# A change to a kernel

A Trainium2 kernel in raw Bass. Each change is traced through the code before it is run; then its result is given, and at the end why.

## The inputs

From the reference program:

~~~python
D_MODEL = 1024
BATCH = 1
SEQ = 512
DEPTH = 2
N_META = 16
POOL_WIDTH = D_MODEL // 2
POOL_WINDOWS = (2, 4, 8, 16)
POOL_GROUPS = len(POOL_WINDOWS)
POOL_GROUP_DIM = POOL_WIDTH // POOL_GROUPS
N_HEADS = 8
QK_NOPE_DIM = 64
QK_ROPE_DIM = 32
QK_HEAD_DIM = QK_NOPE_DIM + QK_ROPE_DIM
V_HEAD_DIM = 64
MLA_WIDTH = N_HEADS * V_HEAD_DIM
KV_LORA_RANK = 256
Q_LORA_RANK = 768
ROPE_THETA = 10000.0
NORM_EPS = 1e-6
Q_BLOCK = 128
MASK_VALUE = -1e30
IN_SPLITS = (POOL_WIDTH, POOL_WIDTH, Q_LORA_RANK, KV_LORA_RANK, QK_ROPE_DIM, MLA_WIDTH, D_MODEL, D_MODEL)
D_IN = sum(IN_SPLITS)
IN_SPLIT_POINTS = tuple(int(v) for v in np.cumsum(IN_SPLITS)[:-1])
DEPTH_2 = 1
N_ATTN_HEADS = 8
SUB_HEAD_DIM = 64
V_HEAD_DIM_2 = 2 * SUB_HEAD_DIM
ATTN_WIDTH = N_ATTN_HEADS * V_HEAD_DIM_2
LAMBDA_BASE = 0.8
LAMBDA_AMP = 0.6
LAMBDA_RATE = 0.3
LRU_WIDTH = 1024
LRU_BLOCKS = 8
LRU_BLOCK_DIM = LRU_WIDTH // LRU_BLOCKS
CONV_WIDTH = 4
CONV_PAD_LEFT = (CONV_WIDTH - 1) // 2
LRU_C = 8.0
def setup_inputs(seed=0):
    out = dict(first_inputs(seed))
    for name, value in second_inputs(seed + 1).items():
        if name != "x":
            out[name + "_2"] = value
    return out
def setup_inputs(seed=0):
    import zlib
    import numpy as np
    out = dict(_drawn_inputs(seed))
    spreads = {}
    factors = {'norm_gain': 3.384,
     'pool_scale': 7.432,
     'q_a_norm_gain': 8.0,
     'kv_a_norm_gain': 8.0,
     'q_norm_gain': 8.0,
     'k_norm_gain': 8.0,
     'b_gates_2': 47.126,
     'q_norm_gain_2': 24.272,
     'k_norm_gain_2': 12.934,
     'attn_subln_gain_2': 109.695,
     'lru_ba_2': 200.0,
     'lru_bi_2': 200.0,
     'norm2_gain_2': 9.779,
     'b_group_router_2': 34.634,
     'b_expert_router_2': 44.8,
     'norm1_gain_2': 3.254,
     'lambda_q1_2': 6.163,
     'lambda_k1_2': 5.797,
     'lambda_k2_2': 5.626,
     'conv_w_2': 27.728,
     'conv_b_2': 64.0,
     'lru_wa_2': 45.512,
     'lru_wi_2': 43.408,
     'lru_lambda_2': 41.824,
     'w_lru_o_2': 8.0}
    for name, (base, spread) in spreads.items():
        noise = np.random.default_rng([zlib.crc32(name.encode()), seed]).standard_normal(out[name].shape)
        drawn = base * np.exp(spread * noise) if base else spread * noise
        out[name] = __import__('jax').numpy.asarray(drawn.astype(out[name].dtype))
    for name, factor in factors.items():
        out[name] = (out[name] * factor).astype(out[name].dtype)
    return out
~~~

## The kernel

This version passes the check below. Parts that the changes do not touch are left out, as marked.

~~~python
import math
from contextlib import ExitStack
import numpy as np
import concourse.bass as bass
from concourse import mybir
from concourse.alu_op_type import AluOpType as ALU
F32 = mybir.dt.float32
I32 = mybir.dt.int32
F32R = mybir.dt.float32r
U32 = mybir.dt.uint32
ACT = mybir.ActivationFunctionType
AX = mybir.AxisListType
P = 128
D = 1024
DC = D // P
SEQ = 512
META = 16
T = META + SEQ
HALF = T // 2
LAYERS = 2
HEADS = 8
NOPE, ROPE, VD = 64, 32, 64
QK = NOPE + ROPE
# ... lines 24 to 26 left out
PG = POOLW // P
# ... lines 28 to 31 left out
PAD = 16
LV = 22
C_U, C_Z, C_Q, C_ROPE, C_ZM, C_GP, C_GM = 0, 512, 1024, 2048, 2080, 2592, 3616
# ... lines 35 to 42 left out
ACCS = 4
# ... lines 44 to 46 left out
K_LT = K_TIE + 16
K_IOTA = K_LT + P
K_TOKEN = K_IOTA + P
# ... lines 50 to 58 left out
SUB = 64
# ... lines 60 to 99 left out
    inv = (10000.0 ** (-(np.arange(0, SUB, 2, dtype=np.float32) / np.float32(SUB)).astype(np.float64)))
# ... lines 101 to 104 left out
class Counts:
# ... lines 106 to 110 left out
        self.layer, self.before = None, {}
    def mark(self, sem, label=None, by=1):
        if self.layer == 0:
            self.before.setdefault(sem.name, self.value.get(sem.name, 0))
        self.value[sem.name] = self.value.get(sem.name, 0) + by
        if label is not None:
            assert (sem.name, label, self.layer) not in self.marks, label
            self.marks[sem.name, label, self.layer] = (self.inside and self.inside[0], self.value[sem.name])
# ... lines 119 to 137 left out
    def at(self, sem, label, back=0):
        if self.known is None:
            return 1
        marks = self.known.marks
        if self.layer is not None and back and self.layer == 0:
            return self.known.before[sem.name]
        if self.layer is not None and (sem.name, label, self.layer) in marks:
            return marks[sem.name, label, self.layer - back][1]
        key = (sem.name, label, None)
        loop, v = marks[key if key in marks else (sem.name, label, LAYERS - 1)]
        return self._value(sem.name, loop, v, back)
# ... lines 149 to 157 left out
def program(nc, a, out, known=None, debug=None):
    n = Counts(known)
    mark, at, now = n.mark, n.at, n.now
    with ExitStack() as ctx:
# ... lines 162 to 171 left out
        hres, hres_split = sb_split("hres", [P, DC, T])
        h, h_split = sb_split("h", [P, DC, T])
        upad, upad_split = sb_split("upad", [P, PG, PAD + T])
        zp, zp_split = sb_split("zp", [P, PG, T])
        latent, latent_split = sb_split("latent", [P, QC + KC, T])
        krope, krope_split = sb_split("krope", [P, 2, T])
        qk, qk_split = sb_split("qk", [P, 2 * HEADS, T])
        v, v_split = sb_split("v", [P, NT, HEADS * VD])
        work, work_split = sb_split("work", [P, DC, T])
        gate = sb("gate", [P, 2, T])
# ... lines 182 to 186 left out
        lv = sb("lv", [P, LV])
# ... lines 188 to 202 left out
        inv = sb("inv", [P, T])
# ... lines 204 to 227 left out
        zp_up = [upad_split[:, g, PAD:] for g in range(PG)]
        zp_low = [zp_split[:, g, :] for g in range(PG)]
        o_up = [qk_split[:, c, :] for c in range(PG)]
        o_low = [o_split[:, c, :] for c in range(PG)]
        m_up = [zp_split[:, c, :] if c < PG else upad_split[:, c - PG, PAD:] for c in range(DC)]
        m_low = [work_split[:, c, :] for c in range(DC)]
# ... lines 234 to 308 left out
        acc = ctx.enter_context(nc.psum_tensor("acc", [P, ACCS, 2, 512], F32))
# ... lines 310 to 312 left out
        act_made = sem("act_made")
        dve_made = sem("dve_made")
        pool_made = sem("pool_made")
# ... lines 316 to 349 left out
        def layer_granules(layer):
# ... lines 351 to 353 left out
            gp, gm = cut("gp", w, C_GP, 256, 4), cut("gm", w, C_GM, 256, 4)
            pup, mup = cut("pup", a["pool_w_up"][layer], 0, 512, 2), cut("mup", a["mla_w_up"][layer], 0, 512, 2)
# ... lines 356 to 386 left out
        COLS2 = {f"{x}{i}": 1024 * j + WIDE * i
                 for j, x in enumerate(("q", "k", "v", "lx", "lg", "ga", "gl")) for i in range(4)}
# ... lines 389 to 401 left out
        for over in ("+",):
            shapes1["gate" + over], shapes1["up" + over] = (0, DC, HID), (1, DC, HID)
            shapes1["down" + over] = (2, HID // P, D)
        background = ([("z", i) for i in range(PG)] + [("pg", i) for i in range(PG)]
# ... lines 406 to 411 stand in the diff
        def gate_uses():
            order = []
            for x in background:
                if x[0] in ("z", "gp"):
                    order.append(x)
            order += [("zm", c) for c in range(PG)] + [("gm", m) for m in range(DC)]
            return {x: i for i, x in enumerate(order)}, order
        gate_no, gate_order = gate_uses()
        def gate_reader(x):
            return {"z": ("zs", x[1]), "gp": ("yp", x[1]), "zm": ("og", x[1]), "gm": ("mg", x[1])}[x[0]]
# ... lines 422 to 434 left out
        JOBS_A = ([(("c", j), f"cq{j // 2}", j % 2) for j in range(QC + KC)]
                  + [(("u", j), f"u{j // 2}", j % 2) for j in range(PG)] + [(("rope", 0), "rope", 0)])
        JOBS_B = ([(("z", j), f"z{j // 2}", j % 2) for j in range(PG)]
                  + [x for m in range(DC) for x in ((("gp", m), f"gp{m // 2}", m % 2), (("yp", m), f"pup{m // 4}", m % 4))])
        JOBS_C = ([(("zm", j), f"zm{j // 2}", j % 2) for j in range(PG)]
# ... lines 440 to 497 left out
        def _(sp):
# ... lines 499 to 501 left out
            sp.wait_ge(pool_made, at(pool_made, "vrows"))
# ... lines 503 to 511 left out
            def load_granule(i, name, src):
                slot = PLACE1[i]
                before = [x for x, place in zip(LAST1[:i], PLACE1) if place == slot]
                if before or n.layer:
                    last = before[-1] if before else [x for x, place in zip(LAST1, PLACE1) if place == slot][-1]
                    sp.wait_ge(psum_filled, at(psum_filled, spent_in(last), back=not before))
# ... lines 518 to 577 left out
            for name in GRANULES2:
# ... lines 579 to 581 left out
                else:
                    last = [x for x, place in zip(LAST1, PLACE1) if place == slot][-1]
                    sp.wait_ge(psum_filled, at(psum_filled, spent_in(last)))
# ... lines 585 to 634 left out
            if debug is not None:
                sp.wait_ge(dve_evacuated, at(dve_evacuated, ("out2", DC - 1)))
                sp.dma_start(debug, hres[:, :, :]).then_inc(stored, 16)
                sp.wait_ge(stored, 16 * QT + 16)
        @block.tensor
        def _(pe):
# ... lines 641 to 659 left out
            def drained():
                last = {x[1].name: x for users in jobs[-ACCS:] for x in users}
                for x in last.values():
# ... lines 663 to 665 left out
                slot = shapes1[name][0]
                pe.wait_ge(w1_loaded[slot], at(w1_loaded[slot], name))
            def product(label, reader, lhs, rhs, rows_=P, at_row=0, before=None):
                dst = accumulator(label, reader)
# ... lines 670 to 675 stand in the diff
                                               start=(k == 0), stop=(k == len(lhs) - 1),
                                               skip_group_check=True)
                done(ins, label)
            def product_split(label, reader, up, low, before=None):
# ... lines 680 to 682 left out
                by = pool_made if jobs_ is JOBS_B else dve_made
                pe.wait_ge(by, at(by, ("wlow",) + label))
                w1, w0 = weight_up(jobs_, j), columns(name, column, ring_split)
                last, rows_ = w1.shape[1] - 1, w1.shape[2]
# ... lines 687 to 692 stand in the diff
                            ins = nc.tensor.matmul(dst[0:rows_, half, 0:HALF], w[:, k, :], x[:, c],
                                                   start=(k == 0 and i == 0), stop=(k == last and i == 2),
                                                   skip_group_check=True)
                done(ins, label)
            def first_products():
                dst = [accumulator(("c", c), act_evacuated) for c in range(2)]
                for k in range(DC):
                    pe.wait_ge(dve_made, at(dve_made, ("hlow", k)))
                    for c in range(2):
                        if k == 0:
                            pe.wait_ge(dve_made, at(dve_made, ("wlow", "c", c)))
                        w1, w0 = weight_up(JOBS_A, c), columns("cq0", c, ring_split)
                        for half in range(2):
                            t = slice(half * HALF, (half + 1) * HALF)
                            for i, (w, x) in enumerate(((w1, h_up[k]), (w1, h_low[k]), (w0, h_up[k]))):
                                ins = nc.tensor.matmul(dst[c][:, half, 0:HALF], w[:, k, :], x[:, t],
                                                       start=(k == 0 and i == 0), stop=(k == DC - 1 and i == 2),
                                                       skip_group_check=True)
# ... lines 711 to 715 left out
            pe.wait_ge(pool_made, at(pool_made, "ones"))
            pe.wait_ge(dve_made, at(dve_made, "blank"))
            dst = accumulator("vecs", dve_evacuated)
            keep_busy(dst[:, 1, :], 7, work[:, 0, 0:512])
# ... lines 720 to 745 left out
            pe.wait_ge(pool_made, at(pool_made, "ones"))
            for n.layer in range(LAYERS):
# ... lines 748 to 760 left out
                for j in range(PG):
                    product_split(("u", j), dve_evacuated, h_up, h_low)
                    if j == 0:
                        pe.wait_ge(pool_made, at(pool_made, "ckv_sum"))
# ... lines 765 to 767 left out
                def unit(j):
# ... lines 769 to 774 left out
                    for k in range(count):
# ... lines 776 to 778 left out
                        if kind == "q":
                            if begins and k % 2 == 0:
                                pe.wait_ge(pool_made, at(pool_made, ("wlow", "qb", k // 2)))
                            w1 = q_up[k // 2][:, k % 2 * 2 * width:(k % 2 + 1) * 2 * width]
                            w0 = weight(f"qb{k // 2}", ring_split)[:, k % 2, :]
                        else:
                            w1, w0 = kv_up[:, k * D:(k + 1) * D], weight("kvb", ring_split)[:, k, :]
                        up, low = cn_up[first + k][:, t0:t0 + nt], cn_low[first + k][:, t0:t0 + nt]
                        for half in range(2):
                            c = slice(half * width, (half + 1) * width)
                            for part, (x, w) in enumerate(((up, w1), (low, w1), (up, w0))):
                                ins = nc.tensor.matmul(dst[0:nt, half, 0:width], x, w[:, c],
                                                       start=(k == 0 and part == 0), stop=(k == count - 1 and part == 2),
                                                       skip_group_check=True)
# ... lines 793 to 836 left out
                def values(pair):
                    hd, i = items[2 * pair]
                    nt = TILES[i][1]
                    pe.wait_ge(act_evacuated, at(act_evacuated, ("t", 2 * pair + 1)))
                    dst = accumulator(("o", pair), act_evacuated)
                    for j in range(i + 1):
                        nk = TILES[j][1]
                        for c in range(2):
                            ins = nc.tensor.matmul(dst[VD * c:VD * c + VD, 0, 0:nt],
                                                   v[0:nk, j, (hd + c) * VD:(hd + c + 1) * VD],
                                                   probsT[c][0:nk, j, 0:nt], start=(j == 0), stop=(j == i),
                                                   skip_group_check=True)
                    done(ins, ("o", pair))
                def back(x):
# ... lines 851 to 853 left out
                    elif kind == "pg":
                        if m == 0:
                            loaded("pg")
                        pe.wait_ge(dve_made, at(dve_made, ("mixed", m)))
                        product(x, dve_evacuated, [weight("pg")[:, m, :]], lambda k: upad[:, m, PAD:])
                    elif kind == "gp":
                        product_split(x, dve_evacuated, h_up, h_low)
                    else:
                        product_split(x, dve_evacuated, zp_up, zp_low,
                                      before=(lambda k: pe.wait_ge(pool_made, at(pool_made, ("zplow", k))))
                                      if m == 0 else None)
                for s in range(STEPS):
                    if s < len(items):
                        scores(s)
                    for x in background_at(s, STEPS):
# ... lines 869 to 878 stand in the diff
                    product_split(("gm", m), dve_evacuated, h_up, h_low)
                    product_split(("ym", m), dve_evacuated, o_up, o_low,
                                  before=(lambda k: pe.wait_ge(dve_made, at(dve_made, ("olow", k))))
                                  if m == 0 else None)
                for m in range(DC):
                    product_split(("out", m), dve_evacuated, m_up, m_low,
                                  before=(lambda k: pe.wait_ge(dve_made, at(dve_made, ("mlow", k))))
                                  if m == 0 else None)
            n.layer = None
            def product2(label, reader, lhs, rhs, before=None):
                dst = accumulator(label, reader)
                for k, w in enumerate(lhs):
                    if before:
                        before(k)
                    ins = nc.tensor.matmul(dst[:, 0, :], w, rhs(k), start=(k == 0), stop=(k == len(lhs) - 1))
                done(ins, label)
            def product3(label, reader, up, low, before=None):
# ... lines 896 to 898 left out
                by = pool_made if i in LOW_BY_POOL else dve_made
                pe.wait_ge(by, at(by, ("wlow",) + label))
                w1, w0 = weight2_up(i), columns2(name, j, ring_split)
                for k in range(DC):
                    if before:
                        before(k)
                    for i, (w, x) in enumerate(((w1, up[k]), (w1, low[k]), (w0, up[k]))):
# ... lines 906 to 912 left out
            def wide_pair(label, reader, name, i, pair, before=None):
# ... lines 914 to 917 left out
                w1, w0 = wide_up(i), weight2(name, ring_split)
                for side in range(2):
                    rows_ = slice((2 * pair + side) * P, (2 * pair + side + 1) * P)
# ... lines 921 to 968 left out
            def lx_passes(step):
                for x in range(passes_to[step], passes_to[step + 1]):
# ... lines 971 to 977 left out
                    w1, w0 = weight2_up(i), columns2(f"lx{c // 2}", c % 2, ring_split)
                    w, moved = ((w1, h2_up), (w1, h2_low), (w0, h2_up))[part]
                    ins = nc.tensor.matmul(lx_at[-1], w[:, k, :], moved[k], start=x == 0, stop=x == LX_PASSES - 1,
                                           skip_group_check=True)
# ... lines 982 to 1024 left out
            def lru(u):
# ... lines 1026 to 1029 left out
                if d == 0:
                    pe.wait_ge(pool_made, at(pool_made, ("conv", c)))
# ... lines 1032 to 1095 left out
            for i in range(QT):
                for j in range(i + 1):
                    lhs = late(K_LT, P) if j == i else ones[:, :]
# ... lines 1099 to 1243 left out
        def _(act):
# ... lines 1245 to 1248 left out
            def flat2(x):
                return x.rearrange("p (a t) -> p a t", a=2)
            for i in range(4):
                act.dma_start(xin[:, i, :], a["x"][0, i * P:(i + 1) * P, :]).then_inc(x_loaded, 16)
            act.dma_start(metain[0:META, :], a["meta_tokens"]).then_inc(x_loaded, 16)
            act.wait_ge(dve_made, at(dve_made, "angles"))
            nc.scalar.activation(sinT, krope[NOPE:QK, 0, :], ACT.Sin).then_inc(act_made, 1)
# ... lines 1256 to 1259 left out
            def squares(c, of, label):
                by = act_evacuated if of in [("x", i) for i in X_BY_ACT] else dve_evacuated
                act.wait_ge(by, at(by, of))
                nc.scalar.activation(latent[:, c, :], hres[:, c, :], ACT.Square).then_inc(squared, 1)
                mark(squared, label)
            def upper(dst, src, label):
                nc.scalar.activation(dst, src, ACT.Copy).then_inc(act_made, 1)
                mark(act_made, label)
            def weights_upper(jobs_, i):
                if i < len(jobs_):
# ... lines 1270 to 1278 left out
                    elif jobs_ is JOBS_A:
                        if n.layer:
                            act.wait_ge(psum_filled, at(psum_filled, ("ym" if i < 2 else "out", DC - 1), back=1))
# ... lines 1282 to 1288 left out
            def weights2_upper(i):
                if i < len(JOBS_2):
# ... lines 1291 to 1293 left out
                    if i < 4:
                        act.wait_ge(psum_filled, at(psum_filled, ("ym" if i < 2 else "out", DC - 1)))
# ... lines 1296 to 1302 left out
            def h_upper(c, of):
# ... lines 1304 to 1306 left out
                nc.scalar.activation(h_up[c], hres[:, c, :], ACT.Copy, scale=vecs[:, g:g + 1]).then_inc(act_made, 1)
# ... lines 1308 to 1327 left out
            for n.layer in range(LAYERS):
# ... lines 1329 to 1337 left out
                for c in range(QC + KC):
# ... lines 1339 to 1342 left out
                    nc.scalar.activation(flat2(latent[:, c, :]), src, ACT.Copy).then_inc(act_evacuated, 1)
# ... lines 1344 to 1385 left out
                def unit_root(j):
# ... lines 1387 to 1390 left out
                    nc.scalar.activation(x, x, ACT.Sqrt, scale=1.0 / QK, bias=small[0:nt, 1:2]).then_inc(act_made, 1)
                    mark(act_made, ("root", kind, i))
                def unit_turned(j):
# ... lines 1394 to 1399 left out
                    nc.scalar.activation((qT if kind == "q" else kT)[0:QK, :, t0:t0 + nt], src, ACT.Copy,
                                         scale=small[0:QK, g:g + 1]).then_inc(act_evacuated, 1)
# ... lines 1402 to 1412 left out
                def gate_free(x):
                    i = gate_no[x]
                    if i >= 2:
                        y = gate_reader(gate_order[i - 2])
                        s_ = dve_evacuated if y[0] in ("z", "yp") else dve_made
                        act.wait_ge(s_, at(s_, y))
                    return gate[:, i % 2, :]
                def back(x):
                    if x[0] in ("z", "gp"):
                        act.wait_ge(dve_evacuated, at(dve_evacuated, x))
                        src, dst = (zp[:, x[1], :], gate_free(x)) if x[0] == "z" else (gate[:, gate_no[x] % 2, :],) * 2
                        nc.scalar.activation(dst, src, ACT.Tanh, scale=0.5).then_inc(act_made, 1)
                        mark(act_made, ("tanh",) + x)
                for s in range(STEPS):
                    if s < len(items):
                        hd, i = items[s]
                        t0, nt = TILES[i]
# ... lines 1430 to 1434 left out
                        nc.scalar.activation(
                            probs[s % 3][0:nt, 0:t0 + nt],
                            acc[0:nt, slot, :, :].rearrange("p a b -> p (a b)")[:, 0:t0 + nt],
                            ACT.Exp, scale=SCALE1, bias=small[0:nt, 2 + s % 3:3 + s % 3],
# ... lines 1439 to 1453 left out
                    if 2 <= s < len(items) + 2:
# ... lines 1455 to 1461 left out
                        ins = nc.scalar.activation(probsT[s % 2][0:META, 0, 0:nt], src[0:META, 0, 0:nt], ACT.Copy)
                        if i:
                            ins = nc.scalar.activation(probsT[s % 2][:, 1:i + 1, 0:nt], src[:, 1:i + 1, 0:nt], ACT.Copy)
                        ins.then_inc(act_evacuated, 1)
                        mark(act_evacuated, ("t", s - 2))
                    for x in background_at(s, STEPS):
                        if x[0] == "pg":
                            act.wait_ge(dve_evacuated, at(dve_evacuated, x))
                            upper(zp_up[x[1]], zp[:, x[1], :], ("zpup", x[1]))
                        else:
                            weights_upper(JOBS_B, job_no[x][1] + 2)
                    if s in (STEPS - 3, STEPS - 2):
                        weights_upper(JOBS_C, 2 * (s - STEPS + 3))
                        weights_upper(JOBS_C, 2 * (s - STEPS + 3) + 1)
                for c in range(PG):
                    act.wait_ge(dve_evacuated, at(dve_evacuated, ("zm", c)))
                    nc.scalar.activation(gate_free(("zm", c)), krope[:, c % 2, :], ACT.Tanh, scale=0.5).then_inc(act_made, 1)
                    mark(act_made, ("tanh", "zm", c))
                    weights_upper(JOBS_C, c + 4)
                for c in range(PG):
                    act.wait_ge(dve_made, at(dve_made, ("og", c)))
                    upper(o_up[c], o[:, c, :], ("oup", c))
                def merged_upper(m):
                    act.wait_ge(dve_made, at(dve_made, ("mg", m)))
                    upper(m_up[m], work[:, m, :], ("mup", m))
                for m in range(DC):
                    act.wait_ge(dve_evacuated, at(dve_evacuated, ("gm", m)))
                    g = gate[:, gate_no["gm", m] % 2, :]
                    nc.scalar.activation(g, g, ACT.Tanh, scale=0.5).then_inc(act_made, 1)
                    mark(act_made, ("tanh", "gm", m))
                    weights_upper(JOBS_C, job_no["gm", m][1] + 4)
                    if m:
                        merged_upper(m - 1)
                    weights_upper(JOBS_C, job_no["ym", m][1] + 4)
# ... lines 1496 to 1498 left out
                for m in range(DC):
                    weights_upper(JOBS_C, job_no["out", m][1] + 4)
                    if here + 1 < LAYERS:
# ... lines 1502 to 1505 left out
                    else:
                        act.wait_ge(dve_evacuated, at(dve_evacuated, ("out", m)))
                        n.layer = None
                        nc.scalar.activation(h2_up[m], xr[:, m, :], ACT.Copy, scale=vec2[:, V_N1 + m:V_N1 + m + 1])\
# ... lines 1510 to 1513 left out
                    if m in (4, 5) and here + 1 < LAYERS:
# ... lines 1515 to 1525 left out
            def evacuated(ins, label):
                ins.then_inc(act_evacuated, 1)
                mark(act_evacuated, label)
            def made(ins, label):
                ins.then_inc(act_made, 1)
                mark(act_made, label)
# ... lines 1532 to 1623 left out
            for c in range(DC + LAG):
# ... lines 1625 to 1627 left out
                if c >= LAG:
# ... lines 1629 to 1631 left out
                    elif i == 0:
                        act.wait_ge(pool_made, at(pool_made, ("conv", DC - 1)))
# ... lines 1634 to 1637 left out
            for c in range(DC):
                act.wait_ge(pool_made, at(pool_made, ("lgs", c)))
# ... lines 1640 to 1812 left out
            act.sem_inc(all_stored, 1)
        @block.vector
        def _(dve):
# ... lines 1816 to 1824 stand in the diff
                dve.wait_ge(dve_step, now(dve_step))
            def made(ins, label):
                ins.then_inc(dve_made, 1)
                mark(dve_made, label)
            def evacuated(ins, label):
                ins.then_inc(dve_evacuated, 1)
                mark(dve_evacuated, label)
            stt, ts = nc.vector.scalar_tensor_tensor, nc.vector.tensor_scalar
            made(nc.vector.memset(work[:, 0, 0:512], 0.0), "blank")
# ... lines 1834 to 1839 left out
            nc.vector.tensor_copy(ang[:, 0:META], const[NOPE:QK, K_META:K_META + META])
            chain(nc.vector.tensor_copy(ang[:, META:T], krope[NOPE:QK, 0, META:T].bitcast(I32)))
            chain(ts(ang[:, META:T], ang[:, META:T], float(META), None, ALU.add))
# ... lines 1843 to 1860 left out
            def lower(dst, src, up, label, of):
                dve.wait_ge(act_made, at(act_made, of))
                made(nc.vector.tensor_tensor(dst, src, up.bitcast(F32), ALU.subtract), label)
# ... lines 1864 to 1911 left out
            for n.layer in range(LAYERS):
# ... lines 1913 to 1975 left out
                def mixed(g):
                    w = 2 ** (g + 1)
                    dve.wait_ge(pool_made, at(pool_made, ("window", g)))
# ... lines 1979 to 1997 left out
                def unit_normed(j):
# ... lines 1999 to 2006 left out
                    if kind == "q":
                        src = acc[0:nt, slot, :, 0:HEADS * QK // 2].rearrange("p a (h c) -> p a h c", c=QK)
                        inv = x.rearrange("p (a h) -> p a h", a=2).unsqueeze(3).to_broadcast([nt, 2, HEADS // 2, QK])
# ... lines 2010 to 2017 left out
                    else:
                        src = acc[0:nt, slot, :, :].rearrange("p a (h c) -> p a h c", h=HEADS // 2)[:, :, :, 0:NOPE]
                        inv = x.rearrange("p (a h) -> p a h", a=2).unsqueeze(3).to_broadcast([nt, 2, HEADS // 2, NOPE])
                        evacuated(nc.vector.tensor_tensor(y.rearrange("p (a h) c -> p a h c", a=2)[:, :, :, 0:NOPE], src, inv,
# ... lines 2022 to 2025 left out
                for j in range(UNITS):
                    unit_sums(j)
                    unit_normed(j)
                    if j == 0:
                        lower(weight("kvb", ring_split), weight("kvb"), kv_up.rearrange("p (k m) -> p k m", k=KC),
# ... lines 2031 to 2034 left out
                def gate_free(x):
                    i = gate_no[x]
                    if i >= 2:
                        y = gate_reader(gate_order[i - 2])
                        s_ = dve_evacuated if y[0] == "yp" else dve_made
                        dve.wait_ge(s_, at(s_, y))
                    return gate[:, i % 2, :]
                def z_gated(m):
                    dve.wait_ge(act_made, at(act_made, ("tanh", "z", m)))
                    made(stt(out=zp[:, m, :], in0=gate[:, gate_no["z", m] % 2, :], scalar=1.0, in1=zp[:, m, :],
                             op0=ALU.add, op1=ALU.mult), ("zs", m))
                def back(x):
# ... lines 2047 to 2067 stand in the diff
                    t0, nt = TILES[i]
                    r = small[0:nt, 5 + s % 3:6 + s % 3]
                    dve.wait_ge(act_evacuated, at(act_evacuated, ("s", s)))
                    chain(nc.vector.reciprocal(r, r))
# ... lines 2072 to 2086 left out
                        normalise(s - 1)
                    for x in background_at(s, STEPS):
                        back(x)
                for i in range(4):
                    weights_lower(JOBS_C, i)
                def out_gated(c):
                    dve.wait_ge(act_made, at(act_made, ("tanh", "zm", c)))
                    g = gate[:, gate_no["zm", c] % 2, :]
                    chain(stt(out=g, in0=g, scalar=1.0, in1=krope[:, c % 2, :], op0=ALU.add, op1=ALU.mult))
                    if c == 0:
                        dve.wait_ge(act_evacuated, at(act_evacuated, ("o", len(items) // 2 - 1)))
                        if n.layer == LAYERS - 1:
                            dve.wait_ge(pool_made, at(pool_made, "no_meta"))
                    made(nc.vector.tensor_tensor(o[:, c, :], o[:, c, :], g, ALU.mult), ("og", c))
                for c in range(PG):
# ... lines 2102 to 2108 stand in the diff
                    weights_lower(JOBS_C, c + 4)
                out_gated(PG - 1)
                for c in range(PG):
                    lower(o_low[c], o[:, c, :], o_up[c], ("olow", c), ("oup", c))
                def merged_lower(m):
# ... lines 2114 to 2120 stand in the diff
                        merged_lower(m - 1)
# ... lines 2122 to 2128 stand in the diff
                    weights_lower(JOBS_C, job_no["ym", m][1] + 4)
                merged_lower(DC - 1)
# ... lines 2131 to 2137 stand in the diff
                        if m:
                            dve.wait_ge(dve_evacuated, at(dve_evacuated, ("out", m - 1)))
                        n.layer = here + 1
                        if m:
# ... lines 2142 to 2150 left out
                    if m in (4, 5) and here + 1 == LAYERS:
# ... lines 2152 to 2155 left out
                if here + 1 < LAYERS:
# ... lines 2157 to 2408 left out
            tokens = spread(late(K_TOKEN, 4), 16)
# ... lines 2410 to 2424 left out
            def weights_low(j):
                i, half = divmod(j, 2)
                dve.wait_ge(w_up_made, j + 1)
                nc.vector.tensor_tensor(granule_half(i, half, "low"), granule_half(i, half, "raw"),
                                        granule_half(i, half, "up").bitcast(F32), ALU.subtract).then_inc(w_low_made, 1)
# ... lines 2430 to 2544 left out
        def _(pool):
            nc.gpsimd.memset(vrows2, 0.0).then_inc(pool_step, 1)
            mark(pool_step)
            nc.gpsimd.memset(vrows, 0.0).then_inc(pool_made, 1)
            mark(pool_made, "vrows")
            nc.gpsimd.memset(ones[:, :], 1.0).then_inc(pool_made, 1)
            mark(pool_made, "ones")
            def chain(ins):
                ins.then_inc(pool_step, 1)
                mark(pool_step)
                pool.wait_ge(pool_step, now(pool_step))
# ... lines 2556 to 2571 left out
            def low_part(dst, src, up, of, label):
                pool.wait_ge(act_made, at(act_made, of))
                nc.gpsimd.tensor_tensor(dst, src, up.bitcast(F32), ALU.subtract).then_inc(pool_made, 1)
                mark(pool_made, label)
# ... lines 2576 to 2579 left out
            for n.layer in range(LAYERS):
                pool.wait_ge(square_sum, at(square_sum, "sum", back=1))
                for c in range(1, QC + KC):
# ... lines 2583 to 2594 left out
                    else:
                        ins.then_inc(pool_made, 1)
                        mark(pool_made, "ckv_sum")
                def heads_low(j):
                    low_part(weight(f"qb{j}", ring_split).rearrange("p k m -> p (k m)"),
                             weight(f"qb{j}").rearrange("p k m -> p (k m)"), q_up[j], ("wup", "qb", j), ("wlow", "qb", j))
                heads_low(0)
                for g in range(PG):
# ... lines 2603 to 2612 left out
                    for j, dst in enumerate(order):
# ... lines 2614 to 2617 left out
                        ins = nc.gpsimd.tensor_tensor(dst[:, lo:], src[:, lo:], src[:, lo - sh:PAD + T - sh], ALU.add)
                        src = dst
                        if j < g:
                            chain(ins)
                    ins.then_inc(pool_made, 1)
                    mark(pool_made, ("window", g))
                for i in range(len(JOBS_B)):
                    weights_low_part(JOBS_B, i)
                    if i == 1 and n.layer == LAYERS - 1:
                        nc.gpsimd.memset(o[:, :, 0:META], 0.0).then_inc(pool_made, 1)
                        mark(pool_made, "no_meta")
                    if JOBS_B[i][0] == ("yp", 0):
                        for g in range(PG):
                            low_part(zp_low[g], zp[:, g, :], zp_up[g], ("zpup", g), ("zplow", g))
                sum_squares("sq", "sum")
            n.layer = None
            def weights2_lower(i):
                label, name, j = JOBS_2[i]
                pool.wait_ge(act_made, at(act_made, ("wup",) + label))
                nc.gpsimd.tensor_tensor(columns2(name, j, ring_split), columns2(name, j), weight2_up(i).bitcast(F32),
                                        ALU.subtract).then_inc(pool_made, 1)
                mark(pool_made, ("wlow",) + label)
            for c in range(DC):
# ... lines 2641 to 2644 left out
                else:
                    pool.wait_ge(pool_made, at(pool_made, ("conv", c - 1)))
# ... lines 2647 to 2656 left out
                nc.gpsimd.tensor_tensor(lru_x[:, c, 0:S], y, z, ALU.add).then_inc(pool_made, 1)
                mark(pool_made, ("conv", c))
            for c in range(DC):
                pool.wait_ge(act_evacuated, at(act_evacuated, ("lg", c)))
                nc.gpsimd.tensor_tensor(gelu[c], gelu[c], inv2, ALU.mult).then_inc(pool_made, 1)
# ... lines 2662 to 2717 left out
~~~

## The check

Each version is built for the chip and then run in the instruction-level simulator with its race detector on. The run must end, and the outputs must be finite and agree with the reference within bounds. A version can fail by a data race, a semaphore race, a deadlock, NaN or inf, wrong values, a read of memory that it has not written, or a refusal by the build. The simulator fills memory that was never written with NaN and refuses most reads of bytes that still belong to an earlier tile.

## Change 1, to the kernel above

~~~diff
--- before.py
+++ after.py
@@ -406,6 +406,9 @@
                       + [x for m in range(DC) for x in (("gp", m), ("yp", m))])
         items_of = [[(2 * pair + j, i) for pair in range(HEADS // 2) for i in tiles_of(l) for j in range(2)]
                     for l in range(LAYERS)]
+        LAST_ONLY = ("z", "pg", "gp", "yp", "zm", "gm", "ym", "out")
+        def without_meta(label):
+            return n.layer == LAYERS - 1 and label[0] in LAST_ONLY
         def background_at(step, steps):
             lo, hi = -(-step * len(background) // steps), -(-(step + 1) * len(background) // steps)
             return background[lo:hi]
@@ -670,6 +673,10 @@
                 for k, w in enumerate(lhs):
                     if before:
                         before(k)
+                    if without_meta(label):
+                        ins = nc.tensor.matmul(dst[at_row:at_row + rows_, 0, :], w, rhs(k)[:, META:],
+                                               start=(k == 0), stop=(k == len(lhs) - 1), skip_group_check=True)
+                        continue
                     for half in range(2):
                         ins = nc.tensor.matmul(dst[at_row:at_row + rows_, half, 0:HALF], w,
                                                rhs(k)[:, half * HALF:(half + 1) * HALF],
@@ -687,6 +694,12 @@
                 for k in range(last + 1):
                     if before:
                         before(k)
+                    if without_meta(label):
+                        for i, (w, x) in enumerate(((w1, up[k]), (w1, low[k]), (w0, up[k]))):
+                            ins = nc.tensor.matmul(dst[0:rows_, 0, :], w[:, k, :], x[:, META:T],
+                                                   start=(k == 0 and i == 0), stop=(k == last and i == 2),
+                                                   skip_group_check=True)
+                        continue
                     for half in range(2):
                         c = slice(half * HALF, (half + 1) * HALF)
                         for i, (w, x) in enumerate(((w1, up[k]), (w1, low[k]), (w0, up[k]))):
@@ -869,10 +882,10 @@
                         back(x)
                     if s < BEHIND:
                         unit_turn(UNITS - BEHIND + s)
+                    if s >= 4 and s % 2 == 0:
+                        values(s // 2 - 2)
                     if 2 <= s < len(items) + 2:
                         turn(s - 2)
-                    if s >= 4 and s % 2 == 0:
-                        values(s // 2 - 2)
                 for c in range(PG):
                     product_split(("zm", c), dve_evacuated, h_up, h_low)
                 for m in range(DC):
@@ -1816,9 +1829,11 @@
             def result(label):
                 dve.wait_ge(psum_filled, at(psum_filled, label))
                 slot = n.slot((label))
-                return acc[:, slot, :, 0:HALF]
+                return acc[:, slot, 0, :] if without_meta(label) else acc[:, slot, :, 0:HALF]
             def flat2(x):
                 return x.rearrange("p (a t) -> p a t", a=2)
+            def tokens(x):
+                return x[:, META:T] if n.layer == LAYERS - 1 else flat2(x)
             def chain(ins):
                 ins.then_inc(dve_step, 1)
                 mark(dve_step)
@@ -2047,21 +2062,21 @@
                     kind, m = x
                     src = result(x)
                     if kind == "z":
-                        evacuated(nc.vector.tensor_tensor(flat2(zp[:, m, :]), src, flat2(inv[:, :]), ALU.mult), x)
+                        evacuated(nc.vector.tensor_tensor(tokens(zp[:, m, :]), src, tokens(inv[:, :]), ALU.mult), x)
                         if m:
                             z_gated(m - 1)
                     elif kind == "pg":
                         if m == 0:
                             z_gated(PG - 1)
                         dve.wait_ge(dve_made, at(dve_made, ("zs", m)))
-                        evacuated(stt(out=flat2(zp[:, m, :]), in0=src, scalar=lv[:, 16 + m:17 + m],
-                                      in1=flat2(zp[:, m, :]), op0=ALU.mult, op1=ALU.mult), x)
+                        evacuated(stt(out=tokens(zp[:, m, :]), in0=src, scalar=lv[:, 16 + m:17 + m],
+                                      in1=tokens(zp[:, m, :]), op0=ALU.mult, op1=ALU.mult), x)
                     elif kind == "gp":
-                        evacuated(nc.vector.tensor_tensor(flat2(gate_free(x)), src, flat2(inv[:, :]), ALU.mult), x)
+                        evacuated(nc.vector.tensor_tensor(tokens(gate_free(x)), src, tokens(inv[:, :]), ALU.mult), x)
                     elif kind == "yp":
                         dve.wait_ge(act_made, at(act_made, ("tanh", "gp", m)))
                         g = gate[:, gate_no["gp", m] % 2, :]
-                        evacuated(stt(out=flat2(work[:, m, :]), in0=flat2(g), scalar=1.0, in1=src,
+                        evacuated(stt(out=tokens(work[:, m, :]), in0=tokens(g), scalar=1.0, in1=src,
                                       op0=ALU.add, op1=ALU.mult), x)
                 def normalise(s):
                     hd, i = items[s]
@@ -2102,7 +2117,7 @@
                     src = result(("zm", c))
                     if c >= 2:
                         dve.wait_ge(dve_made, at(dve_made, ("og", c - 2)))
-                    evacuated(nc.vector.tensor_tensor(flat2(krope[:, c % 2, :]), src, flat2(inv[:, :]), ALU.mult),
+                    evacuated(nc.vector.tensor_tensor(tokens(krope[:, c % 2, :]), src, tokens(inv[:, :]), ALU.mult),
                               ("zm", c))
                     if c:
                         out_gated(c - 1)
@@ -2114,7 +2129,7 @@
                     lower(m_low[m], work[:, m, :], m_up[m], ("mlow", m), ("mup", m))
                 for m in range(DC):
                     src = result(("gm", m))
-                    evacuated(nc.vector.tensor_tensor(flat2(gate_free(("gm", m))), src, flat2(inv[:, :]), ALU.mult),
+                    evacuated(nc.vector.tensor_tensor(tokens(gate_free(("gm", m))), src, tokens(inv[:, :]), ALU.mult),
                               ("gm", m))
                     weights_lower(JOBS_C, job_no["gm", m][1] + 4)
                     if m:
@@ -2122,7 +2137,7 @@
                     src = result(("ym", m))
                     dve.wait_ge(act_made, at(act_made, ("tanh", "gm", m)))
                     g = gate[:, gate_no["gm", m] % 2, :]
-                    evacuated(stt(out=flat2(g), in0=flat2(g), scalar=1.0, in1=src, op0=ALU.add, op1=ALU.mult),
+                    evacuated(stt(out=tokens(g), in0=tokens(g), scalar=1.0, in1=src, op0=ALU.add, op1=ALU.mult),
                               ("ym", m))
                     dve.wait_ge(dve_evacuated, at(dve_evacuated, ("ym", m)))
                     made(nc.vector.tensor_tensor(work[:, m, :], work[:, m, :], g, ALU.add), ("mg", m))
@@ -2131,7 +2146,7 @@
                 here = n.layer
                 for m in range(DC):
                     src = result(("out", m))
-                    evacuated(stt(out=flat2(hres[:, m, :]), in0=src, scalar=0.25, in1=flat2(hres[:, m, :]),
+                    evacuated(stt(out=tokens(hres[:, m, :]), in0=src, scalar=0.25, in1=tokens(hres[:, m, :]),
                                   op0=ALU.mult, op1=ALU.add), ("out", m))
                     weights_lower(JOBS_C, job_no["out", m][1] + 4)
                     if here + 1 < LAYERS:
~~~

### Trace

1. Hunks in order.
- Hunk 1: adds `LAST_ONLY` and `without_meta(label)`, true in layer 1 for z, pg, gp, yp, zm, gm, ym, out.
- Hunk 2: `product` gains one matmul per k into `acc[:, slot, 0, :]` from `rhs(k)[:, META:]`.
- Hunk 3: `product_split` gains three matmuls per k into the same bank from `x[:, META:T]`.
- Hunk 4: in the PE step loop `values(s // 2 - 2)` moves ahead of `turn(s - 2)`; touches `probsT`, `act_evacuated`, `psum_filled`, the `acc` slot order.
- Hunk 5: VectorE `result` returns `acc[:, slot, 0, :]`; a new `tokens(x)` slices columns 16 to 527 in layer 1.
- Hunks 6 to 10: evacuations of z, pg, gp, yp, zm, gm, ym, out use `tokens` on `zp`, `inv`, `gate`, `work`, `krope`, `hres`.

2. Matmul shapes. T = 16 + 512 = 528, so `META:T` has 512 columns. `acc` is [128, 4, 2, 512] fp32; `dst[.., 0, :]` is 512 × 4 = 2048 bytes, one bank. The Trainium skill, "PSUM — Partial Sum Buffer", limits one matmul output to that size, so it fits exactly. For pg, `upad[:, m, PAD:]` has 528 columns and `[:, META:]` leaves 512. `start=(k == 0 and i == 0)` falls on the first matmul, the only group in that bank. `ins` is bound before `continue`, so `done(ins, label)` attaches to the last matmul.

3. Do all readers of those labels use the new layout? All eight labels pass `dve_evacuated` as reader, and each evacuation takes `src = result(...)`. Source [128, 512] meets `tokens(...)` [128, 512], with one PSUM input per instruction. In layer 0 both helpers return the old two-half views. Labels c, u and rope are outside `LAST_ONLY` and keep halves on both sides. `result` calls with `n.layer = None` get False from the first comparison.

4. Does the name `tokens` clash? The vector body later has `tokens = spread(late(K_TOKEN, 4), 16)`. By indentation both bind the same local of `def _(dve)`. The `def` runs first, all calls lie inside the `for n.layer` loop, and the rebinding comes after that loop. The function is intact at every call.

5. `n.layer` in the out loop. `n.layer = here + 1` sits under `if here + 1 < LAYERS:`. If it stayed at 1, trip m = 1 of layer 0 would take the 512-column view. `at(psum_filled, ("out", m))` in `result` must resolve to layer 0's mark on each trip; with layer 1 it would name an increment PE makes only after this evacuation. So the value is `here` again when `result` and `tokens` run. The restoring line is left out.

6. Meta columns 0 to 15 in layer 1. They are no longer written by the evacuations but are still read by full-width instructions: Tanh on `zp`, `gate`, `krope`, then `z_gated`, `upper`, `lower`, the `mg` add. Layer 0 writes `zp`, `gate`, `krope`, `work` and `hres` over all 528 columns through `flat2`, so the bytes are written. The values are stale but finite: tanh is bounded and products of earlier values stay moderate. `o[:, :, 0:META]` is zeroed by the `no_meta` memset, awaited in `out_gated`. All of these operations are per column, and the matmuls now skip those columns, so nothing reaches columns 16 to 527. ScalarE's `h2_up` copy after layer 1 reads hres through `xr`, whose definition is left out.

7. The reorder, run by hand on `probsT`. ScalarE at step s writes `probsT[s % 2]` and marks `("t", s - 2)`, so item i lands in `probsT[i % 2]`. `values(pair)` reads `probsT[0]` and `probsT[1]` after `pe.wait_ge(act_evacuated, at(act_evacuated, ("t", 2 * pair + 1)))`.
- s = 2: turn(0), copy t0 to `probsT[0]`. s = 3: turn(1), copy t1 to `probsT[1]`.
- s = 4, old order: turn(2), values(0). ScalarE's copy t2 overwrites `probsT[0]`, which values(0) reads. Completion of turn(2) says nothing about values(0), so the passing code needs a further wait, in lines that are left out.
- s = 4, new order: values(0), turn(2). The Trainium skill, "TensorE: Matmul & The Clock Gate", states matmuls start and end in program order. The `v` slices are stationary and `probsT` is the moving operand, so turn(2) complete implies values(0) has read `probsT[0]`. Any existing wait on `("o", 0)` is met earlier. The hazard is closed more tightly.
- s = 5: copy t3 to `probsT[1]` follows values(0) in both orders.
- Last trip: s = len(items) + 2 runs the last values; turn is off there, so the order is unchanged.

8. Can values(0) stall before turn(2)? It waits on t1, made at ScalarE step 3 from turn(1), issued at PE step 3. t1 cannot depend on turn(2), which feeds only t2. This wait is satisfiable.

9. The slot wait. `accumulator(("o", p), ...)` takes the next of 4 slots; `drained` shows `jobs[-ACCS:]`, which points to a rotation with a wait on the user four jobs back. Its body is left out, as is whether turn takes a slot. Assume it does, with at most one background job per step (24 jobs over more than 32 steps). Even step s, new order: scores(s), bg, o, t(s-2).
- o waits four back: among step s-1's scores(s-1), bg, or step s-2's t(s-4). Those are evacuated at ScalarE step s-1 or earlier, or VectorE step s-1.
- t(s-2) waits four back: t(s-3) or bg(s-1) or scores(s-1), all from earlier steps.
- Step s+1: scores(s+1) waits on scores(s) or t(s-3); t(s-1) waits on o(p), bg(s) or scores(s). o(p) is evacuated by ScalarE in lines 1439 to 1453 or nearby, left out; in the old order scores(s+2) or bg(s+1)-adjacent jobs waited on it one position later.
Could t(s-1) waiting on o(p) close a cycle? With bg(s+1) present, the sequence is o, t(s-2), scores(s+1), bg(s+1), t(s-1). ScalarE must evacuate o(p) before its copy t(s-1) at step s+1. The step block printed from line 1454 on holds only the t copy, background work and weight parts, so the o evacuation lies before the t copy within its step. If that step is s or s+1, no cycle forms; s+2 would form one. The printed lines do not fix the step.

10. Semaphore values. `mark` counts in emission order and `at` looks up by label from `known`, so swapped `psum_filled` values and `n.slot` results follow the swap on every engine. ScalarE waiting for o then t in step s matches the new PE order. Fewer matmuls change no count, since only `done` increments.

11. Weighing. Shapes, banks and flags close in steps 2 and 3; stale columns stay confined in step 6. No printed line yields a fault. The riskiest new access is values reading `probsT` ahead of turn, closed by the wait on `("t", 2 * pair + 1)` and matmul order. A slot cycle (step 9) and the layer restore (step 5) rest on unseen lines and remain possible only. The version is expected to pass.

Verdict before the run: it passes the check (chance of passing: 80 in 100).

### Result

The version read memory that it had not written, or went out of bounds.

~~~text
RuntimeError: Attempt to read data for sbuf tensor zp (id: 17) accessed memory that's potentially conflicting with
  - zp_split (line 165, 
~~~

## Trying a fix

The message, cut after "line 165,", refuses a read through `zp` of bytes whose latest owner is `zp_split`. Layer 0 writes `m_up[0..3]`, views of `zp_split`, over all 528 columns. In layer 1 the evacuation of z writes only `tokens(zp[:, m, :])`, columns 16 to 527, so column 0 of `zp[:, 0, :]` remains with `zp_split` when ScalarE's Tanh reads `zp[:, x[1], :]` in full. Trace step 6 counted only the `flat2` writes before this handover. The `tokens` edit of z set it off. `work` has the same slip: layer 1's `cn_up` copies write `work_split`, and layer 1's `mg` add reads full `work`. A repair must keep every reader off those columns or write them again under the plain name first. Narrowing the readers fits the change, since its matmuls skip them; the gate, `krope` and `o` steps need the same width.

~~~diff
--- before.py
+++ after.py
@@ -410,4 +410,6 @@
         def without_meta(label):
             return n.layer == LAYERS - 1 and label[0] in LAST_ONLY
+        def kept_columns(x):
+            return x[:, META:T] if n.layer == LAYERS - 1 else x
         def background_at(step, steps):
             lo, hi = -(-step * len(background) // steps), -(-(step + 1) * len(background) // steps)
@@ -1435,5 +1437,6 @@
                         act.wait_ge(dve_evacuated, at(dve_evacuated, x))
                         src, dst = (zp[:, x[1], :], gate_free(x)) if x[0] == "z" else (gate[:, gate_no[x] % 2, :],) * 2
-                        nc.scalar.activation(dst, src, ACT.Tanh, scale=0.5).then_inc(act_made, 1)
+                        nc.scalar.activation(kept_columns(dst), kept_columns(src), ACT.Tanh,
+                                             scale=0.5).then_inc(act_made, 1)
                         mark(act_made, ("tanh",) + x)
                 for s in range(STEPS):
@@ -1481,5 +1484,5 @@
                         if x[0] == "pg":
                             act.wait_ge(dve_evacuated, at(dve_evacuated, x))
-                            upper(zp_up[x[1]], zp[:, x[1], :], ("zpup", x[1]))
+                            upper(kept_columns(zp_up[x[1]]), kept_columns(zp[:, x[1], :]), ("zpup", x[1]))
                         else:
                             weights_upper(JOBS_B, job_no[x][1] + 2)
@@ -1489,16 +1492,17 @@
                 for c in range(PG):
                     act.wait_ge(dve_evacuated, at(dve_evacuated, ("zm", c)))
-                    nc.scalar.activation(gate_free(("zm", c)), krope[:, c % 2, :], ACT.Tanh, scale=0.5).then_inc(act_made, 1)
+                    nc.scalar.activation(kept_columns(gate_free(("zm", c))), kept_columns(krope[:, c % 2, :]),
+                                         ACT.Tanh, scale=0.5).then_inc(act_made, 1)
                     mark(act_made, ("tanh", "zm", c))
                     weights_upper(JOBS_C, c + 4)
                 for c in range(PG):
                     act.wait_ge(dve_made, at(dve_made, ("og", c)))
-                    upper(o_up[c], o[:, c, :], ("oup", c))
+                    upper(kept_columns(o_up[c]), kept_columns(o[:, c, :]), ("oup", c))
                 def merged_upper(m):
                     act.wait_ge(dve_made, at(dve_made, ("mg", m)))
-                    upper(m_up[m], work[:, m, :], ("mup", m))
+                    upper(kept_columns(m_up[m]), kept_columns(work[:, m, :]), ("mup", m))
                 for m in range(DC):
                     act.wait_ge(dve_evacuated, at(dve_evacuated, ("gm", m)))
-                    g = gate[:, gate_no["gm", m] % 2, :]
+                    g = kept_columns(gate[:, gate_no["gm", m] % 2, :])
                     nc.scalar.activation(g, g, ACT.Tanh, scale=0.5).then_inc(act_made, 1)
                     mark(act_made, ("tanh", "gm", m))
@@ -2057,5 +2061,6 @@
                 def z_gated(m):
                     dve.wait_ge(act_made, at(act_made, ("tanh", "z", m)))
-                    made(stt(out=zp[:, m, :], in0=gate[:, gate_no["z", m] % 2, :], scalar=1.0, in1=zp[:, m, :],
+                    made(stt(out=kept_columns(zp[:, m, :]), in0=kept_columns(gate[:, gate_no["z", m] % 2, :]),
+                             scalar=1.0, in1=kept_columns(zp[:, m, :]),
                              op0=ALU.add, op1=ALU.mult), ("zs", m))
                 def back(x):
@@ -2107,11 +2112,13 @@
                 def out_gated(c):
                     dve.wait_ge(act_made, at(act_made, ("tanh", "zm", c)))
-                    g = gate[:, gate_no["zm", c] % 2, :]
-                    chain(stt(out=g, in0=g, scalar=1.0, in1=krope[:, c % 2, :], op0=ALU.add, op1=ALU.mult))
+                    g = kept_columns(gate[:, gate_no["zm", c] % 2, :])
+                    chain(stt(out=g, in0=g, scalar=1.0, in1=kept_columns(krope[:, c % 2, :]),
+                              op0=ALU.add, op1=ALU.mult))
                     if c == 0:
                         dve.wait_ge(act_evacuated, at(act_evacuated, ("o", len(items) // 2 - 1)))
                         if n.layer == LAYERS - 1:
                             dve.wait_ge(pool_made, at(pool_made, "no_meta"))
-                    made(nc.vector.tensor_tensor(o[:, c, :], o[:, c, :], g, ALU.mult), ("og", c))
+                    made(nc.vector.tensor_tensor(kept_columns(o[:, c, :]), kept_columns(o[:, c, :]), g, ALU.mult),
+                         ("og", c))
                 for c in range(PG):
                     src = result(("zm", c))
@@ -2125,7 +2132,9 @@
                 out_gated(PG - 1)
                 for c in range(PG):
-                    lower(o_low[c], o[:, c, :], o_up[c], ("olow", c), ("oup", c))
+                    lower(kept_columns(o_low[c]), kept_columns(o[:, c, :]), kept_columns(o_up[c]),
+                          ("olow", c), ("oup", c))
                 def merged_lower(m):
-                    lower(m_low[m], work[:, m, :], m_up[m], ("mlow", m), ("mup", m))
+                    lower(kept_columns(m_low[m]), kept_columns(work[:, m, :]), kept_columns(m_up[m]),
+                          ("mlow", m), ("mup", m))
                 for m in range(DC):
                     src = result(("gm", m))
@@ -2141,5 +2150,6 @@
                               ("ym", m))
                     dve.wait_ge(dve_evacuated, at(dve_evacuated, ("ym", m)))
-                    made(nc.vector.tensor_tensor(work[:, m, :], work[:, m, :], g, ALU.add), ("mg", m))
+                    made(nc.vector.tensor_tensor(kept_columns(work[:, m, :]), kept_columns(work[:, m, :]),
+                                                 kept_columns(g), ALU.add), ("mg", m))
                     weights_lower(JOBS_C, job_no["ym", m][1] + 4)
                 merged_lower(DC - 1)
@@ -2644,5 +2654,6 @@
                     if JOBS_B[i][0] == ("yp", 0):
                         for g in range(PG):
-                            low_part(zp_low[g], zp[:, g, :], zp_up[g], ("zpup", g), ("zplow", g))
+                            low_part(kept_columns(zp_low[g]), kept_columns(zp[:, g, :]), kept_columns(zp_up[g]),
+                                     ("zpup", g), ("zplow", g))
                 sum_squares("sq", "sum")
             n.layer = None
~~~

In layer 1 every printed reader between the narrowed evacuations and the matmuls now takes columns 16 to 527, which that layer writes, so neither `zp` nor `work` is read where a split view owns the bytes. Widths agree at 512, and no semaphore count moves. A left-out full-width reader may remain, and the reordered `values` and `turn` run past this fault for the first time. Both risks look smaller than the case for passing. Chance of passing: 80 in 100.

The patched version passed the check.

The run confirms that with the printed readers narrowed no refused read is left, and that the moved `values` passes; it was not made on a chip. The patch removes the refused reads and keeps the whole change; by the printed code columns 16 to 527 come out the same with or without it. That the `krope` and `o` steps "need the same width" is not shown: no run narrowed the other readers and left those steps at full width. `out_gated` still waits for the `no_meta` memset, whose columns the narrowed `o` steps no longer read; both could go if no left-out line reads those columns of `o`.

## Why change 1 failed

The deciding rule comes from the check: most reads are refused when their bytes still belong to another name, even if the reading name once wrote them. Before the change, layer 1's `flat2` evacuations rewrote every column under the plain name ahead of the readers. These operations work per column and the changed matmuls read `META:` only, so by the printed code the checker alone objects (chip not run).

The trace in hindsight. Step 6 visited the place and stopped too early, at "so the bytes are written." It asked whether the bytes were ever written, not under which name they were last written. The printed definitions of `zp_low` and `m_up` held the answer.

For `work` the same refusal would likely have come later; no run had the `zp` readers narrowed and the `work` readers left full.

Step 6's "products of earlier values stay moderate" was neither shown by the trace nor refuted by a run. Step 11's "No printed line yields a fault" is false, and it ranked the `probsT` reorder as the riskiest access.

The slot cycle of step 9 and the layer restore of step 5 did not show: the patched version left those lines alone and passed.

To carry over. When a change narrows the columns a producer writes, list every remaining full-width reader of that tensor and find the last writer of the dropped columns. If that writer used another name for the same bytes, such as the split alias here, most reads of them are refused even though the bytes were written.
